# A change to a kernel

A Trainium2 kernel in raw Bass. Each change is traced through the code before it is run; then its result is given, and at the end why.

## The inputs

From the reference program:

~~~python
D_MODEL = 1024
BATCH = 1
SEQ = 256
DEPTH = 2
DEC_BATCH = 8
DEC_SEQ = 8
PAST_LEN = 1024
PAGE_SIZE = 128
N_META = 16
EPS = 1e-6
POOL_WINDOWS = (2, 4, 8, 16)
N_POOL_GROUPS = len(POOL_WINDOWS)
POOL_GROUP = D_MODEL // N_POOL_GROUPS
POOL_BUF = max(POOL_WINDOWS) - 1
N_HEADS = 16
Q_LORA = 384
KV_LORA = 256
QK_NOPE = 64
QK_ROPE = 32
V_HEAD = 64
ROPE_BASE = 10000.0
Q_BLOCK = 128
ATTN_SCALE = (QK_NOPE + QK_ROPE) ** -0.5
D_FF = 2816
N_EXPERTS = 8
TOP_K = 2
N_POOL_LAYERS = (DEPTH + 1) // 2
N_ATTN_LAYERS = DEPTH // 2
kernel_name = 'hybrid_pool_mla_moe_step'
~~~

The reference program's inputs, by name, type and shape:

~~~text
x_prompt: float32 [1, 256, 1024]
x_sample: float32 [8, 8, 1024]
cache_ckv: float32 [1, 81, 128, 256]
cache_kpe: float32 [1, 81, 128, 32]
state_pool: float32 [1, 8, 15, 1024]
page_table: int32 [8, 8]
meta_tokens: float32 [16, 1024]
g_mix: float32 [2, 1024]
g_ffn: float32 [2, 1024]
g_final: float32 [1024]
pool_w: float32 [1, 4, 256, 256]
pool_scale: float32 [1, 1024]
mla_w_in: float32 [1, 1024, 672]
mla_g_q: float32 [1, 384]
mla_g_kv: float32 [1, 256]
mla_w_uq: float32 [1, 384, 1536]
mla_w_uk: float32 [1, 256, 16, 64]
mla_w_uv: float32 [1, 256, 16, 64]
mla_w_o: float32 [1, 1024, 1024]
ffn_w_gate: float32 [1, 1024, 2816]
ffn_w_up: float32 [1, 1024, 2816]
ffn_w_down: float32 [1, 2816, 1024]
moe_w_router: float32 [1, 1024, 8]
moe_b_router: float32 [1, 8]
moe_w_gate: float32 [1, 8, 1024, 2816]
moe_w_up: float32 [1, 8, 1024, 2816]
moe_w_down: float32 [1, 8, 2816, 1024]
~~~

## The kernel

This version passes the check below. Parts that the changes do not touch are left out, as marked.

~~~python
from contextlib import ExitStack
import numpy as np
import concourse.bass as bass
from concourse import mybir
F32 = mybir.dt.float32
F32R = mybir.dt.float32r
BF16 = mybir.dt.bfloat16
I32 = mybir.dt.int32
ALU = mybir.AluOpType
ACT = mybir.ActivationFunctionType
AX = mybir.AxisListType
P = 128
D = 1024
KD = D // P
# ... lines 15 to 17 left out
T = SMP + TP
NT = 3
TT = T // NT
# ... lines 21 to 24 left out
QL, KL, NOPE, ROPE, VH = 384, 256, 64, 32, 64
HALF = ROPE // 2
# ... lines 27 to 33 left out
NE = 8
CAP = 128
MAXI = 2 * T // CAP + NE
NEG = -1e30
LOW = -3e38
CW = 256
NC = FF // CW
UNIT = KD * CW
# ... lines 42 to 47 left out
KB = [(0, 128), (128, 128), (256, 16)]
TAIL, T0 = 32, TP - 32
GROUP = P // TAIL
AU = [u for g in range(H // GROUP) for u in [("tail", g)] + [("head", h) for h in range(GROUP * g, GROUP * g + GROUP)]]
# ... lines 52 to 58 stand in the diff
    COL[_k] = (NCOL, NCOL + _w)
    NCOL += _w
for _k, _w in _WP:
    COL[_k] = (NPOOL, NPOOL + _w)
    NPOOL += _w
def shape_constants():
    c, pooling = np.zeros((P, NCOL), np.float32), np.zeros((P, NPOOL), np.float32)
    def put(name, a):
        (pooling if name[0] == "p" and name != "part" else c)[:a.shape[0], COL[name][0]:COL[name][1]] = a.reshape(a.shape[0], -1)
    put("ident", np.eye(P))
    put("upper", np.triu(np.ones((TT, TT)), 1))
    put("iota", np.tile(np.arange(P), (P, 1)))
    put("part", np.arange(P)[:, None])
    r = np.arange(P)[:, None]
    put("mask", np.where(np.arange(2 * P)[None] <= P + r, 0.0, NEG))
    put("maskt", np.where(np.arange(TP)[None] <= T0 + r % TAIL, 0.0, NEG))
    put("maskd", np.where(np.arange(NS)[None] <= r % NS, 0.0, NEG))
    pos = np.concatenate([np.tile(PAST + np.arange(NS), NB), np.arange(TP)]).astype(np.float32)
    freqs = (np.float32(1) / np.float32(10000.0) ** (np.arange(HALF, dtype=np.float32) * np.float32(2.0 / ROPE))).astype(np.float32)
# ... lines 78 to 84 stand in the diff
        return ((a[:, None] <= b[None]) & (a[:, None] > b[None] - w)) / n - (a[:, None] == b[None])
    m0, m1 = np.zeros((2, TT, 4, TT))
    tail, state = np.zeros((TT, 4, 16)), np.zeros((NB * BUF, 4, SMP))
    first = TT - SMP
    for g, w in enumerate(WINDOWS):
        m0[SMP:, g, SMP:] = band(np.arange(first), np.arange(first), w)
        s = np.arange(NS)
        one = ((s[:, None] <= s[None]) & (s[:, None] > s[None] - w)) / w - (s[:, None] == s[None])
        old = (np.arange(BUF)[:, None] - BUF > s[None] - w) / w
# ... lines 94 to 105 left out
def program(nc, a, o):
    ctx = ExitStack()
    top = [16640]
    def place(name, shape, dtype, off=None):
        n = 4 * int(np.prod(shape[1:]))
        if off is None:
            off = top[0]
            top[0] += (n + 31) // 32 * 32
        return nc.alloc_sbuf_tensor_at(name, shape, dtype, offset=off)
    X = place("X", [TT, NT, D], F32)
    H_OFF = top[0]
    HN = place("HN", [TT, NT, D], F32)
    HT_OFF = top[0]
    HT = place("HT", [P, KD, T], F32)
    CN = place("CN", [P, NCOL], F32)
    SCR_OFF = top[0]
    SCR = place("SCR", [P, D], F32)
    G_OFF = top[0]
    G = [place(f"G{i}", [TT, D], F32) for i in range(3)]
    GQ = place("GQ", [TT, QL], F32)
    GKV = place("GKV", [TT, KL], F32)
    SS = place("SS", [TT, 32], F32)
    RS = place("RS", [TT, 32], F32)
    ZB = place("ZB", [1, 512], BF16)
# ... lines 130 to 133 left out
    WR = place("WR", [P, KD, NE], F32)
    BR = place("BR", [TT, NE], F32)
    NHALF = place("NHALF", [TT, 2], F32)
    A = top[0]
# ... lines 138 to 174 left out
    S2 = get.cur[0]
# ... lines 176 to 189 left out
    KVN = get("KVN", [TT, NT, KV])
    CKT = get("CKT", [P, 2, T])
    KPT = get("KPT", [QH, T])
    PR = place("PR", [TT, NT, PROJ], F32, H_OFF)
    CQT = place("CQT", [P, 3, T], F32, H_OFF + 8064)
    OT = place("OT", [P, KD, T], F32, HT_OFF)
# ... lines 196 to 201 left out
    WO = place("WO", [P, KD, D], F32, S5)
# ... lines 203 to 218 left out
    ATL = [place("ATL0", [P, 2, CAP], F32R, H_OFF + 10240), get("ATL1", [P, 2, CAP], F32R)]
    YH = place("YH", [P, D], F32R, G_OFF)
    YL = place("YL", [P, D], F32R, G_OFF + 4096)
    SEL = place("SEL", [TT, NT, CAP], F32R, HT_OFF)
    G1 = place("G1", [P, T], F32, HT_OFF + 1536)
    G2 = place("G2", [P, T], F32, HT_OFF + 2880)
    W1 = place("W1", [P, T], F32, HT_OFF + 4224)
    W2 = place("W2", [P, T], F32, HT_OFF + 5568)
    SWH = place("SWH", [P, T], F32R, HT_OFF + 6912)
    SWL = place("SWL", [P, T], F32R, HT_OFF + 8256)
    T1 = place("T1", [P, T], F32, SCR_OFF)
    T2 = place("T2", [P, T], F32, SCR_OFF + 1344)
# ... lines 231 to 241 stand in the diff
    PS = ctx.enter_context(nc.psum_tensor("PS", [P, 8, 512], F32))
    def sem(name):
        return ctx.enter_context(nc.semaphore(name))
    def cn(name, rows=P):
        return (CP if name in dict(_WP) else CN)[0:rows, COL[name][0]:COL[name][1]]
    ident = cn("ident")
    x_in, consts_in, gains_in = sem("x_in"), sem("consts_in"), sem("gains_in")
    gain1_in, gain4_in, smallgains_in = sem("gain1_in"), sem("gain4_in"), sem("smallgains_in")
    gain3_in = sem("gain3_in")
    pool_in = sem("pool_in")
    gu_in = [sem(f"gu_in{i}") for i in range(RING_D)]
    dn_in = [sem(f"dn_in{i}") for i in range(RING_D)]
    raw_in = [sem(f"raw_in{i}") for i in range(RING)]
    unit_high, unit_low, unit_used = sem("unit_high"), sem("unit_low"), sem("unit_used")
    win_in, wuq_in, wuk_in, wuv_in, wo_in = (sem(n) for n in ("win_in", "wuq_in", "wuk_in", "wuv_in", "wo_in"))
    cache_in = [sem(f"cache_in{i}") for i in range(3)]
    pages_in, knew_in, router_in = sem("pages_in"), sem("knew_in"), sem("router_in")
    squares = [sem(f"squares{i}") for i in range(5)]
    normed = [sem(f"normed{i}") for i in range(5)]
    turned = {i: sem(f"turned{i}") for i in (1, 2, 3)}
    turned_act = {i: sem(f"turned_act{i}") for i in (1, 2, 3)}
    turned_dve = {i: sem(f"turned_dve{i}") for i in (1, 2, 3)}
    pool_mm, pool_act, pool_dve, pool_y, pool_out = (sem(n) for n in ("pool_mm", "pool_act", "pool_dve", "pool_y", "pool_out"))
    x_pooled, x_dense, x_mixed, x_added = (sem(n) for n in ("x_pooled", "x_dense", "x_mixed", "x_added"))
    gate_mm, silu_done, act_made, act_high, act_low = (
        sem(n) for n in ("gate_mm", "silu_done", "act_made", "act_high", "act_low"))
    stored = sem("stored")
    dve_step = sem("dve_step")
    act_step = sem("act_step")
    inverse_root, inverse_root_qk = [sem(f"inverse_root{i}") for i in range(5)], sem("inverse_root_qk")
    pool_step = sem("pool_step")
# ... lines 273 to 275 left out
        def link(ins):
            n[0] += 1
            ins.then_inc(s, 1)
            eng.wait_ge(s, base + n[0])
        link.n = n
        return link
    proj_mm, proj_out = sem("proj_mm"), sem("proj_out")
    sq_q = sem("sq_q")
    latent_ready, cq_ready = sem("latent_ready"), sem("cq_ready")
    lat_t, lat_e = sem("lat_t"), sem("lat_e")
    q_mm, q_ev, q_rot, qt_t, qt_act, qt_dve = (sem(n) for n in ("q_mm", "q_ev", "q_rot", "qt_t", "qt_act", "qt_dve"))
    k_mm, k_ev, kpe_copied, v_mm, v_ev, uk_t, uk_ev, ql_mm, ql_ev, qp_copied = (
        sem(n) for n in ("k_mm", "k_ev", "kpe_copied", "v_mm", "v_ev", "uk_t", "uk_ev", "ql_mm", "ql_ev", "qp_copied"))
    s_mm, s_nm, s_exp, s_norm, s_pt, s_ptc, s_o, s_oc = (
        sem(n) for n in ("s_mm", "s_nm", "s_exp", "s_norm", "s_pt", "s_ptc", "s_o", "s_oc"))
    d_ct, d_cte_act, d_cte_dve, d_s, d_nm, d_exp, d_pt, d_ptc_act, d_ptc_dve, d_o, d_ol, d_olt, d_olc = (
# ... lines 292 to 299 stand in the diff
    item_step = sem("item_step")
    diag_made = sem("diag_made")
    def load_dense(sp, c, slot):
        cols = slice(c * CW, (c + 1) * CW)
        if c >= RING_D:
            sp.wait_ge(unit_used, 3 * (c - RING_D) + 2)
        for g, w in enumerate(("ffn_w_gate", "ffn_w_up")):
            sp.dma_start(PAIR[slot][:, :, g, :], a[w][0, :, cols].rearrange("(k p) f -> p k f", p=P)).then_inc(gu_in[slot], 16)
        if c >= RING_D:
            sp.wait_ge(unit_used, 3 * (c - RING_D) + 3)
        sp.dma_start(RAW[3 * slot + 2][:, :].rearrange("p (j d) -> p j d", d=D),
                     a["ffn_w_down"][0, cols, :].rearrange("(j p) d -> p j d", p=P)).then_inc(dn_in[slot], 16)
    def load_unit(sp, e, n):
        (c, u), slot = UNITS[n], n % RING
        cols, one = slice(c * CW, (c + 1) * CW), bass.ds(e, 1)
# ... lines 315 to 333 left out
    def _(sp):
        sp.dma_start(X[0:SMP, 0, :], a["x_sample"].rearrange("b s d -> (b s) d")).then_inc(x_in, 16)
        sp.dma_start(X[SMP:SMP + META, 0, :], a["meta_tokens"]).then_inc(x_in, 16)
        sp.dma_start(X[SMP + META:TT, 0, :], a["x_prompt"][0, 0:TT - SMP - META, :]).then_inc(x_in, 16)
# ... lines 338 to 352 left out
        sp.dma_start(WR[:, :, :], a["moe_w_router"][0].rearrange("(k p) n -> p k n", p=P)).then_inc(router_in, 16)
        sp.dma_start(BR[:, :], a["moe_b_router"][0:1, :].partition_broadcast(TT)).then_inc(router_in, 16)
        sp.wait_ge(x_pooled, NT)
        sp.dma_start(G[0][:, :], a["g_mix"][1:2, :].partition_broadcast(TT)).then_inc(gain1_in, 16)
# ... lines 357 to 362 left out
        sp.dma_start(G[2][:, :], a["g_ffn"][1:2, :].partition_broadcast(TT)).then_inc(gain3_in, 16)
# ... lines 364 to 383 left out
        sp.wait_ge(qp_copied, 1)
        sp.dma_start(WO[:, :, :], a["mla_w_o"][0].rearrange("(k p) n -> p k n", p=P)).then_inc(wo_in, 16)
        for b in range(3, NB):
            sp.wait_ge(d_o, b - 2)
# ... lines 388 to 393 stand in the diff
        def load_rest(e, j):
            for n in range(RING, NU):
                sp.wait_ge(unit_used, NU * (j + 1) + n - RING + 1)
                load_unit(sp, e, n)
        sp.wait_ge(items_known, 2)
        before_last = sp.value_load(NI[0:1, 1:2], min_val=1, max_val=MAXI - 1)
        with sp.Fori(0, before_last) as j:
            e = sp.value_load(EI[0:1, bass.ds(j, 1)], min_val=0, max_val=NE - 1)
            e_next = sp.value_load(EI[0:1, 1:MAXI][:, bass.ds(j, 1)], min_val=0, max_val=NE - 1)
# ... lines 403 to 409 left out
    def _(pool):
        count = [0]
        def store(dst, src):
            count[0] += 16
            pool.dma_start(dst, src).then_inc(stored, 16)
        nc.gpsimd.memset(NHALF[:, :], -0.5).then_inc(pool_step, 1)
        pool.wait_ge(pool_step, 1)
        steps = [1]
        def inverse_roots(i, step, width, done):
            cols = slice(i, i + step * (width - 1) + 1, step)
            steps[0] += 1
            nc.gpsimd.tensor_scalar(RS[:, cols], SS[:, cols], EPS, None, ALU.add).then_inc(pool_step, 1)
            pool.wait_ge(pool_step, steps[0])
            nc.gpsimd.tensor_tensor(RS[:, cols], RS[:, cols], NHALF[:, 0:width], ALU.pow).then_inc(done, 1)
        def roots_of(n):
            for t in range(NT):
                pool.wait_ge(squares[n], t + 1)
                inverse_roots(3 * n + t, 1, 1, inverse_root[n])
        roots_of(0)
        pool.wait_ge(normed[0], NT)
        pool.dma_start(o["pool_prompt"][0, 0], HN[TT - BUF:TT, 2, :]).then_inc(pool_out, 16)
        for b in range(NB):
            pool.dma_start(o["pool_sample"][0, b, BUF - NS:BUF, :], HN[b * NS:(b + 1) * NS, 0, :]).then_inc(pool_out, 16)
# ... lines 433 to 460 left out
    def _(act):
        link = linker(act, act_step)
        def squares_of(n, ready):
            for t in range(NT):
                ready(t)
                if t:
                    act.wait_ge(squares[n], t)
                nc.scalar.activation(SCR[0:TT, :], X[:, t, :], ACT.Square, scale=1 / 32,
                                     accum_out=SS[:, 3 * n + t:3 * n + t + 1]).then_inc(squares[n], 1)
        def turn_out(n, dst):
            for d in range(1, KD, 2):
                act.wait_ge(turned[n], d + 1)
                nc.scalar.copy(dst[:, d, :], PS[:, d, 0:T]).then_inc(turned_act[n], 1)
# ... lines 474 to 507 left out
        for t in range(NT):
# ... lines 509 to 515 left out
            nc.scalar.activation(SCR[0:TT, 0:QL], PR[:, t, 0:QL], ACT.Square, scale=float(QL) ** -0.5,
                                 accum_out=SS[:, 15 + t:16 + t]).then_inc(sq_q, 1)
            act.wait_ge(sq_q, 2 * t + 1)
            nc.scalar.activation(SCR[0:TT, 0:KL], PR[:, t, QL:QL + KL], ACT.Square, scale=1 / 16,
                                 accum_out=SS[:, 18 + t:19 + t]).then_inc(sq_q, 1)
# ... lines 521 to 530 left out
        for h in range(H):
            for c in range(2):
                n = 2 * h + c
                if n % 4 == 3:
                    act.wait_ge(uk_t, n + 1)
                    src = PS[0:NOPE, 4 + n // 4 % 2, :].rearrange("p (i x) -> p i x", i=2)
# ... lines 537 to 541 left out
        def cache_out(b, g):
            act.wait_ge(d_ct, 6 * b + g + 1)
            part, half = g // 2, g % 2
            lo, hi = (NOPE, QH) if part == 2 else (0, P)
            nc.scalar.copy(CT[b % 2][lo:hi, part, half * 512:half * 512 + 512], PS[lo:hi, 3 + g % 2, :]).then_inc(d_cte_act, 1)
        for g in CTE_ACT:
            cache_out(0, g)
        for u in range(NAU + 2):
            if u < NAU:
# ... lines 551 to 553 left out
                for i, (lo, hi) in enumerate(parts):
                    nc.scalar.activation(probs[:, lo:hi], probs[:, lo:hi], ACT.Exp, scale=SCALE, bias=st[:, 2 + i:3 + i],
                                         accum_out=st[:, 4 + i:5 + i]).then_inc(s_exp, 2 // len(parts))
            if u >= 2:
                w = u - 2
                act.wait_ge(s_pt, w + 1)
                if AU[w][0] == "head":
                    nc.scalar.copy(PPT[w % 2][:, :], PS[:, 3 + w % 2, 0:384]).then_inc(s_ptc, 2)
                else:
                    nc.scalar.copy(PPT[w % 2][:, 0:256], PS[:, 3 + w % 2, 0:256]).then_inc(s_ptc, 1)
                    nc.scalar.copy(PPT[w % 2][0:16, 256:384], PS[0:16, 3 + w % 2, 256:384]).then_inc(s_ptc, 1)
        for b in range(NB):
# ... lines 566 to 569 left out
            nc.scalar.activation(PD[:, 0:PAST], PS[:, 0:2, :].rearrange("p b n -> p (b n)"), ACT.Exp, scale=SCALE,
                                 bias=DS[:, 3:4], accum_out=DS[:, 4:5]).then_inc(d_exp, 1)
            nc.scalar.activation(PD[:, PAST:PAST + NS], DM[:, :], ACT.Exp, scale=SCALE,
                                 bias=DS[:, 3:4], accum_out=DS[:, 5:6]).then_inc(d_exp, 1)
            act.wait_ge(d_pt, 3 * b + 1)
            nc.scalar.copy(PDT[:, 0:4, :].rearrange("p a q -> p (a q)"), PS[:, 5, :]).then_inc(d_ptc_act, 1)
            if b + 1 < NB:
                cache_out(b + 1, 5)
            if b:
                latent_out(b - 1)
        latent_out(NB - 1)
# ... lines 581 to 596 stand in the diff
                nc.scalar.copy(XN[:, half * 512:(half + 1) * 512], PS[:, 6 + half, :]).then_inc(i_n, 1)
        def tokens_high(m):
            for g in range(2):
                act.wait_ge(i_xt, 2 * m + g + 1)
                nc.scalar.copy(XH[:, 4 * g:4 * g + 4, :].rearrange("p k c -> p (k c)"), PS[:, turned_bank(g), :]).then_inc(i_xh, 1)
        def sums_out(used):
            act.wait_ge(unit_used, used)
# ... lines 604 to 617 stand in the diff
            for c in range(NC):
                act.wait_ge(unit_used, NU * (j + 1) + UNITS.index((c, 1)) + 1)
                if c:
                    act.wait_ge(i_a, NC * j + c)
                nc.scalar.activation(EG[:, :], PS[:, c % 3, 0:CW], ACT.Silu).then_inc(i_sg, 1)
                if c >= 1:
                    act.wait_ge(i_t, NC * j + c)
# ... lines 625 to 631 stand in the diff
        act.wait_ge(x_added, (n_items + 1) * (2 * NT))
        squares_of(4, lambda t: None)
    @block.vector
    def _(dve):
        link = linker(dve, dve_step)
        V_ = nc.vector
        link(V_.memset(ZB[:, :], 0.0))
        def norm(n, gain):
            for t in range(NT):
                i = 3 * n + t
                dve.wait_ge(inverse_root[n], t + 1)
                V_.scalar_tensor_tensor(out=HN[:, t, :], in0=X[:, t, :], scalar=RS[:, i:i + 1], in1=gain,
                                        op0=ALU.mult, op1=ALU.mult).then_inc(normed[n], 1)
        def turn_out(n, dst):
            for d in range(0, KD, 2):
                dve.wait_ge(turned[n], d + 1)
                V_.tensor_copy(dst[:, d, :], PS[:, d, 0:T]).then_inc(turned_dve[n], 1)
        def split_low(dst, src, high, n):
            dve.wait_ge(unit_high, n + 1)
            V_.tensor_tensor(dst, src, high.bitcast(F32), ALU.subtract).then_inc(unit_low, 1)
# ... lines 652 to 656 left out
        for t in range(NT):
            for half in range(2):
                dve.wait_ge(pool_y, 2 * t + half + 1)
                cols = slice(half * 512, half * 512 + 512)
# ... lines 661 to 697 left out
        for t in range(NT):
            for half in range(2):
                cols = slice(half * 512, half * 512 + 512)
# ... lines 701 to 709 left out
        cos = cn("cos", TT).rearrange("p (t f) -> p t f", t=NT)
        sin = cn("sin", TT).rearrange("p (t f) -> p t f", t=NT)
# ... lines 712 to 767 left out
        def cache_out(b, g):
            dve.wait_ge(d_ct, 6 * b + g + 1)
            part, half = g // 2, g % 2
# ... lines 771 to 774 left out
        for u in range(NAU + 4):
            if u < NAU:
# ... lines 777 to 784 left out
                V_.tensor_scalar(st[:, 2:2 + len(parts)], st[:, 0:len(parts)], -SCALE, None, ALU.mult).then_inc(s_nm, 1)
# ... lines 786 to 794 left out
            if u - 4 in PAIR_DONE:
                p = PAIR_DONE[u - 4]
                dve.wait_ge(s_o, u - 3)
                V_.tensor_copy(OT[:, p, SMP:T], PS[:, 5 + p % 3, 0:TP]).then_inc(s_oc, 1)
        def latent_output(b):
            dve.wait_ge(d_o, b + 1)
            V_.tensor_scalar(OL[:, :], PS[:, 7, 0:KL], DS[:, 7:8], None, ALU.mult).then_inc(d_ol, 1)
        for b in range(NB):
# ... lines 803 to 808 left out
            V_.tensor_scalar(DS[:, 3:4], DS[:, 2:3], -SCALE, None, ALU.mult).then_inc(d_nm, 1)
# ... lines 810 to 813 left out
            link(V_.tensor_tensor(DS[:, 6:7], DS[:, 4:5], DS[:, 5:6], ALU.add))
            link(V_.reciprocal(DS[:, 7:8], DS[:, 6:7]))
            dve.wait_ge(d_pt, 3 * b + 2)
            V_.tensor_copy(PDT[:, 4:8, :].rearrange("p a q -> p (a q)"), PS[:, 6, :]).then_inc(d_ptc_dve, 1)
            dve.wait_ge(d_pt, 3 * b + 3)
            V_.tensor_copy(PDT[0:NS, 8, :], PS[0:NS, 2, P:2 * P]).then_inc(d_ptc_dve, 1)
# ... lines 820 to 906 stand in the diff
            lk(V_.tensor_scalar(TS[:, :], cn("iota", TT), RC[:, 8, t:t + 1], None, ALU.is_equal))
            V_.scalar_tensor_tensor(out=SEL[:, t, :], in0=cn("iota", TT), scalar=RC[:, 9, t:t + 1], in1=TS[:, :],
                                    op0=ALU.is_equal, op1=ALU.add).then_inc(i_sel, 1)
            if t == NT - 1:
                dve.wait_ge(i_sel, NT * m + NT)
                lk(V_.tensor_scalar(RC[:, 8:10, :], RC[:, 8:10, :], -float(CAP), None, ALU.add))
        def way_back(lk, step):
            if step == 0:
                lk(V_.scalar_tensor_tensor(out=T1[:, :], in0=G1[:, :], scalar=PJ[:, :], in1=W1[:, :],
                                           op0=ALU.is_equal, op1=ALU.mult))
                lk(V_.scalar_tensor_tensor(out=T2[:, :], in0=G2[:, :], scalar=PJ[:, :], in1=W2[:, :],
                                           op0=ALU.is_equal, op1=ALU.mult))
# ... lines 919 to 921 left out
            else:
                lk(V_.tensor_copy(SWH[:, :], T1[:, :]))
                V_.tensor_tensor(SWL[:, :], T1[:, :], SWH[:, :].bitcast(F32), ALU.subtract).then_inc(i_sw, 1)
        def tokens_low(m):
            for g in range(2):
                dve.wait_ge(i_xh, 2 * m + g + 1)
                V_.tensor_tensor(XL[:, 4 * g:4 * g + 4, :].rearrange("p k c -> p (k c)"), PS[:, turned_bank(g), :],
                                 XH[:, 4 * g:4 * g + 4, :].rearrange("p k c -> p (k c)").bitcast(F32),
                                 ALU.subtract).then_inc(i_xl, 1)
        def sums_low(m):
            dve.wait_ge(i_yh, m + 1)
            V_.tensor_tensor(YL[:, :], PS[:, 4:6, :].rearrange("p b n -> p (b n)"), YH[:, :].bitcast(F32),
                             ALU.subtract).then_inc(i_yl, 1)
        def add_outputs(m, t):
            for half in range(2):
                n = 2 * t + half
                cols = slice(half * 512, half * 512 + 512)
                dve.wait_ge(i_o, 6 * m + n + 1)
                V_.tensor_tensor(X[:, t, cols], X[:, t, cols], PS[0:TT, out_bank(n), :], ALU.add).then_inc(x_added, 1)
        def act_low_part(c, j):
            dve.wait_ge(i_ath, NC * j + c + 1)
            V_.tensor_tensor(ATL[c % 2][:, :, :].rearrange("p k c -> p (k c)"), PS[:, 3, 0:CW],
# ... lines 944 to 949 stand in the diff
        n_items = dve.value_load(NI[0:1, 0:1], min_val=1, max_val=MAXI)
        with dve.Fori(0, n_items) as j:
            ilink = linker(dve, item_step, j * (NT + 6))
# ... lines 953 to 960 left out
            for c in range(NC):
# ... lines 962 to 964 left out
                V_.tensor_tensor(EA[:, :], EG[:, :], PS[:, c % 3, CW:2 * CW], ALU.mult).then_inc(i_a, 1)
# ... lines 966 to 989 left out
    def _(pe):
        mm = nc.tensor.matmul
        def turn(n):
            for d in range(KD):
                for t in range(NT):
                    if d == 0:
                        pe.wait_ge(normed[n], t + 1)
                    ins = nc.tensor.transpose(PS[:, d, t * TT:(t + 1) * TT], HN[:, t, d * P:(d + 1) * P],
                                              ident[0:TT, 0:TT])
                ins.then_inc(turned[n], 1)
# ... lines 1000 to 1009 left out
        for d in range(KD):
            g, cols = d // 2, slice(d * P, (d + 1) * P)
            for t in range(NT):
                mm(PS[:, d, t * TT:(t + 1) * TT], HN[:, t, cols], pm[min(t, 1)][:, g, :], start=(t == 0), stop=False,
                   skip_group_check=True)
            for t in range(NT - 1):
                mm(PS[:, d, (t + 1) * TT:(t + 1) * TT + 16], HN[:, t, cols], tail[:, g, :], start=False, stop=False,
                   skip_group_check=True)
            mm(PS[:, d, 0:SMP], ST[:, cols], state[:, g, :], start=False, stop=True,
               skip_group_check=True).then_inc(pool_mm, 1)
# ... lines 1020 to 1035 left out
        def dense_step(c, q):
# ... lines 1037 to 1048 left out
            for j in range(2):
                pe.wait_ge(act_low, 2 * q + j + 1)
                for t in range(NT):
                    for n in range(2):
                        cols = slice(j * D + n * 512, j * D + n * 512 + 512)
# ... lines 1054 to 1074 left out
        for n in range(6):
            rows = QH if n == 5 else P
            for t in range(NT):
                src = PR[:, t, n * P:(n + 1) * P] if n < 3 else KVN[:, t, (n - 3) * P:(n - 2) * P] if n < 5 \
# ... lines 1079 to 1135 left out
        def turn_cache(b, g):
            part, half = g // 2, g % 2
# ... lines 1138 to 1207 left out
        for b in range(NB):
# ... lines 1209 to 1231 left out
            nc.tensor.transpose(PS[0:NS, 2, P:2 * P], PD[:, PAST:PAST + NS], ident).then_inc(d_pt, 1)
# ... lines 1233 to 1239 left out
            for i in range(NPG):
                mm(PS[:, 7, 0:KL], PDT[:, i, :], CC[b % 3][:, i, 0:KL], start=(i == 0), stop=False)
            mm(PS[:, 7, 0:KL], PDT[0:NS, NPG, :], KNEW[:, b, :], start=False, stop=True).then_inc(d_o, 1)
# ... lines 1243 to 1245 left out
        for h in range(H):
            lo = h % 2 * VH
            for c in range(2):
                ins = mm(PS[lo:lo + VH, h // 8, (h // 2 % 4) * SMP:(h // 2 % 4 + 1) * SMP],
                         WUV[:, c, h * VH:(h + 1) * VH], OLT[:, c, h, :], start=(c == 0), stop=(c == 1),
                         skip_group_check=True)
            if h % 8 == 7:
# ... lines 1253 to 1286 stand in the diff
                for t in range(NT):
                    for src in (HNH, HNL):
                        ins = mm(PS[:, 6 + half, :], SEL[:, t, :], src[:, t, half * 512:(half + 1) * 512],
                                 start=(t == 0 and src is HNH), stop=(t == NT - 1 and src is HNL))
                ins.then_inc(i_g, 1)
        def turn_tokens(m):
            for g in range(2):
                pe.wait_ge(i_n, 2 * m + g + 1)
                for d in range(4):
                    ins = nc.tensor.transpose(PS[:, turned_bank(g), d * CAP:(d + 1) * CAP],
                                              XN[:, (4 * g + d) * P:(4 * g + d + 1) * P], ident)
                ins.then_inc(i_xt, 1)
        def send_back(m, t):
# ... lines 1300 to 1302 left out
            for half in range(2):
                n = 2 * t + half
                if n >= 2:
                    pe.wait_ge(x_added, 6 * m + n - 1)
# ... lines 1307 to 1320 stand in the diff
                    n = UNITS.index((c, u))
                    pe.wait_ge(unit_low, NU * (j + 1) + n + 1)
                    for k in range(KD // 2):
                        kk = u * KD // 2 + k
                        cols = slice(k * 2 * CW, (k + 1) * 2 * CW)
                        ins = three(PS[:, c % 3, :], XH[:, kk, :], XL[:, kk, :], UH[n % HIGH][:, cols],
                                    LOW_[n % RING][:, cols], kk == 0, kk == KD - 1)
# ... lines 1328 to 1335 left out
            def down(c):
# ... lines 1337 to 1339 left out
                for i in range(CW // P):
                    for h in range(2):
                        cols = slice(i * D + h * 512, i * D + h * 512 + 512)
# ... lines 1343 to 1358 left out
            turn_tokens(j + 1)
            down(NC - 1)
        for t in range(NT):
            send_back(n_items, t)
    ctx.close()
def q_bank(t, i):
    return (3 * t + i) % 8
CTE_ACT, CTE_DVE = (0, 1, 5), (2, 3, 4)
def splits_after(c):
# ... lines 1368 to 1373 stand in the diff
    return 6 + n % 2
_INS = ["x_prompt", "x_sample", "cache_ckv", "cache_kpe", "state_pool", "page_table", "meta_tokens",
        "g_mix", "g_ffn", "g_final", "pool_w", "pool_scale",
        "mla_w_in", "mla_g_q", "mla_g_kv", "mla_w_uq", "mla_w_uk", "mla_w_uv", "mla_w_o",
# ... lines 1378 to 1397 left out
~~~

## The check

Each version is built for the chip and then run in the instruction-level simulator with its race detector on. The run must end, and the outputs must be finite and agree with the reference within bounds. A version can fail by a data race, a semaphore race, a deadlock, NaN or inf, wrong values, a read of memory that it has not written, or a refusal by the build. The simulator fills memory that was never written with NaN and refuses most reads of bytes that still belong to an earlier tile.

## Change 1, to the kernel above

~~~diff
--- before.py
+++ after.py
@@ -52,7 +52,7 @@
 NAU = len(AU)
 PAIR_DONE = {AU.index(("head", 2 * p + 1)): p for p in range(H // 2)}
 _W = [("ident", 128), ("upper", TT), ("iota", 128), ("part", 1), ("mask", 2 * P), ("maskt", TP), ("maskd", NS),
-      ("cos", NT * HALF), ("sin", NT * HALF), ("eidx", NE), ("items", MAXI)]
+      ("cos", NT * HALF), ("sin", NT * HALF), ("ridx", NE), ("tri", NE * NE), ("steps", NE * NT), ("items", MAXI)]
 _WP = [("pm0", 4 * TT), ("pm1", 4 * TT), ("ptail", 4 * 16), ("pstate", 4 * SMP)]
 COL, NCOL, NPOOL = {}, 0, 0
 for _k, _w in _W:
@@ -78,7 +78,11 @@
     ang = (pos[:, None] * freqs[None]).astype(np.float32).reshape(NT, TT, HALF).swapaxes(0, 1)
     put("cos", np.cos(ang))
     put("sin", np.sin(ang))
-    put("eidx", np.tile(np.arange(NE), (P, 1)))
+    put("ridx", np.tile(NE - np.arange(NE), (P, 1)))
+    put("tri", np.tile(np.tril(np.ones((NE, NE))).reshape(1, -1), (P, 1)))
+    steps = np.tile(CAP * np.arange(NT), (NE, 1))
+    steps[0, 0] = -1
+    put("steps", np.tile(steps.reshape(1, -1), (P, 1)))
     put("items", np.tile(np.arange(MAXI), (P, 1)))
     def band(a, b, w):
         n = np.minimum(b[None] + 1, w)
@@ -231,11 +235,15 @@
     TS = place("TS", [TT, CAP], F32, SCR_OFF + 2688)
     RT = place("RT", [TT, 10, NT, NE], F32, G_OFF)
     RC = get("RC", [TT, 12, NT])
-    TO = place("TO", [P, 6, NE], F32, G_OFF + 1024)
+    TO = place("TO", [P, 4, NE], F32, G_OFF + 1024)
     IE = place("IE", [1, MAXI, NE], F32, G_OFF + 1216)
     EF = place("EF", [1, MAXI], F32, G_OFF + 1664)
-    DG = place("DG", [TT, TT], F32, G_OFF + 1728)
+    FL = place("FL", [P, NE, NT], F32, G_OFF + 1728)
+    TR = place("TR", [P, NE, NE], F32, G_OFF + 1824)
     ONE = place("ONE", [TT, P], F32, G_OFF + 2176)
+    DG = [place(f"DG{i}", [TT, NT, TT], F32, off)
+          for i, off in enumerate((SCR_OFF, SCR_OFF + 1344, SCR_OFF + 2688, G_OFF + 2688))]
+    HT3 = place("HT3", [P, KD, T], F32, S2 + 12288)
     EI = get("EI", [1, MAXI], I32)
     NI = get("NI", [1, 2], I32)
     PJ = get("PJ", [P, 1])
@@ -292,8 +300,8 @@
         sem(n) for n in ("d_ct", "d_cte_act", "d_cte_dve", "d_s", "d_nm", "d_exp", "d_pt", "d_ptc_act",
                          "d_ptc_dve", "d_o", "d_ol", "d_olt", "d_olc"))
     do_mm, do_ev, wo_mm = sem("do_mm"), sem("do_ev"), sem("wo_mm")
-    r_mm, r_cnt_mm, r_dve, r_act, r_bce, items_known = (
-        sem(n) for n in ("r_mm", "r_cnt_mm", "r_dve", "r_act", "r_bce", "items_known"))
+    r_mm, r_cnt_mm, r_dve, r_act, items_known = (
+        sem(n) for n in ("r_mm", "r_cnt_mm", "r_dve", "r_act", "items_known"))
     hn_high, hn_low = sem("hn_high"), sem("hn_low")
     i_sel, i_g, i_n, i_xt, i_xh, i_xl, i_sg, i_a, i_t, i_ath, i_atl, i_yh, i_yl, i_sw, i_o = (
         sem(n) for n in ("i_sel", "i_g", "i_n", "i_xt", "i_xh", "i_xl", "i_sg", "i_a", "i_t", "i_ath", "i_atl", "i_yh", "i_yl", "i_sw", "i_o"))
@@ -388,6 +396,8 @@
             load_cache(b)
         sp.wait_ge(wo_mm, 2 * NT)
         for n in range(RING):
+            if 4 * UNIT * (n + 1) > S2 + 12288 - A and 4 * UNIT * n <= S2 + 12288 - A:
+                sp.wait_ge(r_mm, 1)
             load_unit(sp, 0, n)
         sp.wait_ge(normed[3], NT)
         sp.dma_start(G[2][:, :], a["g_final"].rearrange("(a d) -> a d", a=1).partition_broadcast(TT)).then_inc(gain4_in, 16)
@@ -581,16 +591,29 @@
         for g in range(2):
             act.wait_ge(do_mm, g + 1)
             nc.scalar.copy(OT[:, 4 * g:4 * g + 4, 0:SMP], PS[:, g, 0:4 * SMP].rearrange("p (k t) -> p k t", k=4)).then_inc(do_ev, 1)
-        squares_of(3, lambda t: act.wait_ge(x_mixed, t + 1))
-        turn_out(3, HT)
-        for t in range(NT):
+        def square(t):
+            act.wait_ge(x_mixed, 2 * t + 2)
+            nc.scalar.activation(SCR[0:TT, :], X[:, t, :], ACT.Square, scale=1 / 32,
+                                 accum_out=SS[:, 9 + t:10 + t]).then_inc(squares[3], 1)
+            act.wait_ge(squares[3], t + 1)
+        def high_tokens(t):
             act.wait_ge(normed[3], t + 1)
             nc.scalar.copy(HNH[:, t, :], HN[:, t, :]).then_inc(hn_high, 1)
+        def turned_out(t):
+            act.wait_ge(turned[3], 2 * t + 1)
+            nc.scalar.copy(HT3[:, 0:4, t * TT:(t + 1) * TT], PS[:, 0, 0:4 * TT].rearrange("p (d t) -> p d t", d=4))\
+              .then_inc(turned_act[3], 1)
+        square(0)
+        high_tokens(0)
+        square(1)
+        turned_out(0)
+        high_tokens(1)
+        turned_out(1)
+        square(2)
+        turned_out(2)
+        high_tokens(2)
         act.wait_ge(r_dve, 1)
         nc.scalar.activation(RC[:, 6:8, :], RC[:, 4:6, :], ACT.Exp).then_inc(r_act, 1)
-        for i in range(4):
-            act.wait_ge(r_cnt_mm, 1 + NT * (i + 1))
-            nc.scalar.copy((G1, G2, W1, W2)[i][:, :], PS[:, 4 + i, 0:T]).then_inc(r_bce, 1)
         def tokens_in(m):
             for half in range(2):
                 act.wait_ge(i_g, 2 * m + half + 1)
@@ -604,14 +627,15 @@
             nc.scalar.copy(YH[:, :], PS[:, 4:6, :].rearrange("p b n -> p (b n)")).then_inc(i_yh, 1)
         act.wait_ge(items_known, 2)
         n_items = act.value_load(NI[0:1, 0:1], min_val=1, max_val=MAXI)
-        tokens_in(0)
         with act.Fori(0, n_items) as j:
             def split(n):
                 split_high(UH[n % HIGH][:, :], RAW[n % RING][:, :], NU * (j + 1) + n, raw_in[n % RING],
                            32 * (NU // RING * j + n // RING + 1))
             split(0)
+            tokens_in(j)
             tokens_high(j)
             split(1)
+            act.wait_ge(r_cnt_mm, 5)
             sums_out(NU * (j + 1))
             split(2)
             split(3)
@@ -625,7 +649,6 @@
                     nc.scalar.copy(ATH[(c - 1) % 2][:, :, :].rearrange("p k c -> p (k c)"), PS[:, 3, 0:CW]).then_inc(i_ath, 1)
                 for n in splits_after(c):
                     split(n)
-            tokens_in(j + 1)
             act.wait_ge(i_t, NC * j + NC)
             nc.scalar.copy(ATH[(NC - 1) % 2][:, :, :].rearrange("p k c -> p (k c)"), PS[:, 3, 0:CW]).then_inc(i_ath, 1)
         sums_out(NU * (n_items + 1))
@@ -820,87 +843,81 @@
             if b + 1 < NB:
                 cache_out(b + 1, 4)
         latent_output(NB - 1)
-        for t in range(NT):
-            for half in range(2):
-                cols = slice(half * 512, half * 512 + 512)
-                dve.wait_ge(wo_mm, 2 * t + half + 1)
-                ins = V_.tensor_tensor(X[:, t, cols], X[:, t, cols], PS[0:TT, 2 + 2 * t + half, :], ALU.add)
-                if half == 0:
-                    link(ins)
-            ins.then_inc(x_mixed, 1)
-            dve.wait_ge(x_mixed, t + 1)
-        dve.wait_ge(gain3_in, 16)
-        norm(3, G[2][:, :])
-        turn_out(3, HT)
-        dve.wait_ge(stored, 16 * (2 + 2 * NT))
-        for t in range(NT):
+        def mix_in(t, half):
+            cols = slice(half * 512, half * 512 + 512)
+            dve.wait_ge(wo_mm, 2 * t + half + 1)
+            V_.tensor_tensor(X[:, t, cols], X[:, t, cols], PS[0:TT, 2 + 2 * t + half, :], ALU.add).then_inc(x_mixed, 1)
+        def norm_tile(t):
+            dve.wait_ge(inverse_root[3], t + 1)
+            V_.scalar_tensor_tensor(out=HN[:, t, :], in0=X[:, t, :], scalar=RS[:, 9 + t:10 + t], in1=G[2][:, :],
+                                    op0=ALU.mult, op1=ALU.mult).then_inc(normed[3], 1)
+        def turned_out(t):
+            dve.wait_ge(turned[3], 2 * t + 2)
+            V_.tensor_copy(HT3[:, 4:8, t * TT:(t + 1) * TT], PS[:, 1, 0:4 * TT].rearrange("p (d t) -> p d t", d=4))\
+              .then_inc(turned_dve[3], 1)
+        def low_tokens(t):
             dve.wait_ge(hn_high, t + 1)
             V_.tensor_tensor(HNL[:, t, :], HN[:, t, :], HNH[:, t, :].bitcast(F32), ALU.subtract).then_inc(hn_low, 1)
+        dve.wait_ge(gain3_in, 16)
+        dve.wait_ge(stored, 16 * (2 + 2 * NT))
+        mix_in(0, 0)
+        mix_in(0, 1)
+        norm_tile(0)
+        mix_in(1, 0)
+        mix_in(1, 1)
+        turned_out(0)
+        norm_tile(1)
+        low_tokens(0)
+        mix_in(2, 0)
+        turned_out(1)
+        low_tokens(1)
+        mix_in(2, 1)
+        norm_tile(2)
+        turned_out(2)
+        low_tokens(2)
         def rt(i):
             return RT[:, i, :, :]
         def rc(i):
             return RC[:, i, :]
         def wide(x):
             return x.unsqueeze(2).to_broadcast([TT, NT, NE])
-        eidx = cn("eidx", TT).unsqueeze(1).to_broadcast([TT, NT, NE])
+        logits = PS[0:TT, 2, 0:NT * NE].rearrange("p (t e) -> p t e", t=NT)
+        hots = RT[:, 2:4, :, :]
+        ridx = cn("ridx", TT).unsqueeze(1).to_broadcast([TT, NT, NE])
         link(V_.memset(ONE[:, :], 1.0))
+        dve.wait_ge(router_in, 32)
         dve.wait_ge(r_mm, 1)
-        link(V_.tensor_copy(rt(0), PS[0:TT, 0, 0:NT * NE].rearrange("p (t e) -> p t e", t=NT)))
-        dve.wait_ge(router_in, 32)
-        link(V_.tensor_tensor(rt(1), rt(0), BR[:, :].unsqueeze(1).to_broadcast([TT, NT, NE]), ALU.add))
-        def one_hot_of_max(src, dst, c):
-            link(V_.tensor_reduce(rc(c), src, AX.X, ALU.max))
-            link(V_.tensor_tensor(rt(6), src, wide(rc(c)), ALU.is_equal))
-            link(V_.tensor_scalar(rt(6), rt(6), -float(NE), float(NE), ALU.mult, ALU.add))
-            link(V_.tensor_tensor(rt(6), rt(6), eidx, ALU.add))
-            link(V_.tensor_reduce(rc(c + 1), rt(6), AX.X, ALU.min))
-            link(V_.tensor_tensor(dst, eidx, wide(rc(c + 1)), ALU.is_equal))
-        one_hot_of_max(rt(1), rt(3), 0)
-        link(V_.scalar_tensor_tensor(out=rt(4), in0=rt(3), scalar=LOW, in1=rt(1), op0=ALU.mult, op1=ALU.add))
-        one_hot_of_max(rt(4), rt(5), 2)
-        for i, hot in ((8, 3), (9, 5)):
-            link(V_.tensor_tensor(rt(6), rt(0), rt(hot), ALU.mult))
-            link(V_.tensor_reduce(rc(i), rt(6), AX.X, ALU.add))
-        link(V_.tensor_tensor(rc(10), rc(8), rc(9), ALU.max))
-        link(V_.tensor_tensor(rc(4), rc(8), rc(10), ALU.subtract))
-        V_.tensor_tensor(rc(5), rc(9), rc(10), ALU.subtract).then_inc(r_dve, 1)
-        V_.tensor_tensor(rt(8), rt(3), rt(5), ALU.add).then_inc(diag_made, 1)
-        dve.wait_ge(r_act, 1)
-        link(V_.tensor_tensor(rc(10), rc(6), rc(7), ALU.add))
-        link(V_.reciprocal(rc(11), rc(10)))
-        link(V_.tensor_tensor(rc(6), rc(6), rc(11), ALU.mult))
-        link(V_.tensor_tensor(rc(7), rc(7), rc(11), ALU.mult))
+        link(V_.tensor_tensor(rt(1), logits, BR[:, :].unsqueeze(1).to_broadcast([TT, NT, NE]), ALU.add))
+        def one_hot_of_max(src, dst):
+            link(V_.tensor_reduce(rc(0), src, AX.X, ALU.max))
+            link(V_.tensor_tensor(rt(6), src, wide(rc(0)), ALU.is_equal))
+            link(V_.tensor_tensor(rt(6), rt(6), ridx, ALU.mult))
+            link(V_.tensor_reduce(rc(1), rt(6), AX.X, ALU.max))
+            link(V_.tensor_tensor(dst, rt(6), wide(rc(1)), ALU.is_equal))
+        one_hot_of_max(rt(1), rt(2))
+        link(V_.scalar_tensor_tensor(out=rt(4), in0=rt(2), scalar=LOW, in1=rt(1), op0=ALU.mult, op1=ALU.add))
+        one_hot_of_max(rt(4), rt(3))
+        V_.tensor_tensor(rt(8), rt(2), rt(3), ALU.add).then_inc(diag_made, 1)
+        def pick(src, dst):
+            for i in range(2):
+                ins = V_.tensor_tensor(RT[:, 6 + i, :, :], src, hots[:, i, :, :], ALU.mult)
+            link(ins)
+            link(V_.tensor_reduce(dst, RT[:, 6:8, :, :], AX.X, ALU.add))
+        pick(logits, RC[:, 2:4, :])
+        link(V_.tensor_tensor(rc(0), rc(2), rc(3), ALU.max))
+        V_.tensor_tensor(RC[:, 4:6, :], RC[:, 2:4, :], RC[:, 0:1, :].to_broadcast([TT, 2, NT]), ALU.subtract).then_inc(r_dve, 1)
         dve.wait_ge(r_cnt_mm, 1)
-        link(V_.tensor_copy(rt(9), PS[0:TT, 1, 0:NT * NE].rearrange("p (t e) -> p t e", t=NT)))
-        link(V_.tensor_copy(TO[:, 0, :], PS[:, 2, 0:NE]))
-        link(V_.tensor_scalar(TO[:, 1, :], TO[:, 0, :], 0.0, None, ALU.is_gt))
-        for m in range(1, NT):
-            link(V_.scalar_tensor_tensor(out=TO[:, 1, :], in0=TO[:, 0, :], scalar=float(m * CAP), in1=TO[:, 1, :],
-                                         op0=ALU.is_gt, op1=ALU.add))
-        link(V_.tensor_scalar(TO[:, 1, 0:1], TO[:, 1, 0:1], 1.0, None, ALU.max))
-        link(V_.tensor_copy(TO[:, 2, :], TO[:, 1, :]))
-        for e in range(1, NE):
-            link(V_.tensor_tensor(TO[:, 2, e:e + 1], TO[:, 2, e:e + 1], TO[:, 2, e - 1:e], ALU.add))
+        link(V_.tensor_tensor(FL[:, :, :], PS[:, 3, 64:64 + NE].unsqueeze(2).to_broadcast([P, NE, NT]),
+                              cn("steps").rearrange("p (e m) -> p e m", e=NE), ALU.is_gt))
+        link(V_.tensor_reduce(TO[:, 1, :], FL[:, :, :], AX.X, ALU.add))
+        link(V_.tensor_tensor(TR[:, :, :], TO[:, 1:2, :].to_broadcast([P, NE, NE]),
+                              cn("tri").rearrange("p (e f) -> p e f", e=NE), ALU.mult))
+        link(V_.tensor_reduce(TO[:, 2, :], TR[:, :, :], AX.X, ALU.add))
         link(V_.tensor_tensor(TO[:, 3, :], TO[:, 2, :], TO[:, 1, :], ALU.subtract))
-        V_.tensor_scalar(NI[0:1, 1:2], TO[0:1, 2, NE - 1:NE], -1.0, None, ALU.add)
-        V_.tensor_copy(NI[0:1, 0:1], TO[0:1, 2, NE - 1:NE]).then_inc(items_known, 1)
-        link(V_.tensor_tensor(IE[:, :, :], CN[0:1, COL["items"][0]:COL["items"][1]].unsqueeze(2).to_broadcast([1, MAXI, NE]),
-                              TO[0:1, 2:3, :].to_broadcast([1, MAXI, NE]), ALU.is_ge))
-        link(V_.tensor_reduce(EF[:, :], IE[:, :, :], AX.X, ALU.add))
-        V_.tensor_scalar(EI[:, :], EF[:, :], float(NE - 1), None, ALU.min).then_inc(items_known, 1)
-        link(V_.tensor_scalar(TO[:, 4, :], TO[:, 3, :], float(CAP), None, ALU.mult))
-        link(V_.tensor_tensor(rt(9), rt(9), TO[0:TT, 4:5, :].to_broadcast([TT, NT, NE]), ALU.add))
-        for i, hot in ((8, 3), (9, 5)):
-            link(V_.tensor_tensor(rt(6), rt(9), rt(hot), ALU.mult))
-            link(V_.tensor_reduce(rc(i), rt(6), AX.X, ALU.add))
-        for i, c in enumerate((8, 9, 6, 7)):
-            for t in range(NT):
-                n = NT * i + t
-                if n:
-                    dve.wait_ge(r_cnt_mm, 1 + n)
-                V_.tensor_scalar(DG[:, :], ident[0:TT, 0:TT], RC[:, c, t:t + 1], None, ALU.mult).then_inc(diag_made, 1)
-        dve.wait_ge(r_bce, 4)
-        link(V_.tensor_copy(PJ[:, :], cn("part")))
+        link(V_.scalar_tensor_tensor(out=rt(9), in0=TO[0:TT, 3:4, :].to_broadcast([TT, NT, NE]), scalar=float(CAP),
+                                     in1=PS[0:TT, 3, 0:NT * NE].rearrange("p (t e) -> p t e", t=NT), op0=ALU.mult, op1=ALU.add))
+        pick(rt(9), RC[:, 8:10, :])
+        link(V_.tensor_copy(RC[:, 2:4, :], RC[:, 8:10, :]))
         def select(lk, m, t):
             if not (isinstance(m, int) and t == 0):
                 dve.wait_ge(i_sel, NT * m + t)
@@ -944,6 +961,23 @@
                              ATH[c % 2][:, :, :].rearrange("p k c -> p (k c)").bitcast(F32), ALU.subtract).then_inc(i_atl, 1)
         for t in range(NT):
             select(link, 0, t)
+        V_.tensor_scalar(NI[0:1, 1:2], TO[0:1, 2, NE - 1:NE], -1.0, None, ALU.add)
+        V_.tensor_copy(NI[0:1, 0:1], TO[0:1, 2, NE - 1:NE]).then_inc(items_known, 1)
+        link(V_.tensor_tensor(IE[:, :, :], CN[0:1, COL["items"][0]:COL["items"][1]].unsqueeze(2).to_broadcast([1, MAXI, NE]),
+                              TO[0:1, 2:3, :].to_broadcast([1, MAXI, NE]), ALU.is_ge))
+        link(V_.tensor_reduce(EF[:, :], IE[:, :, :], AX.X, ALU.add))
+        V_.tensor_scalar(EI[:, :], EF[:, :], float(NE - 1), None, ALU.min).then_inc(items_known, 1)
+        dve.wait_ge(r_act, 1)
+        link(V_.tensor_tensor(rc(10), rc(6), rc(7), ALU.add))
+        link(V_.reciprocal(rc(11), rc(10)))
+        link(V_.tensor_tensor(RC[:, 6:8, :], RC[:, 6:8, :], RC[:, 11:12, :].to_broadcast([TT, 2, NT]), ALU.mult))
+        for i, c in enumerate((2, 3, 6, 7)):
+            V_.tensor_tensor(DG[i][:, :, :], ident[0:TT, 0:TT].unsqueeze(1).to_broadcast([TT, NT, TT]),
+                             RC[:, c, :].unsqueeze(2).to_broadcast([TT, NT, TT]), ALU.mult).then_inc(diag_made, 1)
+        for i in range(4):
+            dve.wait_ge(r_cnt_mm, 2 + i)
+            link(V_.tensor_copy((G1, G2, W1, W2)[i][:, :], PS[:, spread_bank(i), 0:T]))
+        link(V_.tensor_copy(PJ[:, :], cn("part")))
         V_.tensor_scalar(SWH[:, :], W1[:, :], 0.0, None, ALU.mult)
         V_.tensor_scalar(SWL[:, :], W1[:, :], 0.0, None, ALU.mult).then_inc(i_sw, 1)
         dve.wait_ge(items_known, 2)
@@ -1253,34 +1287,45 @@
                 ins.then_inc(do_mm, 1)
         pe.wait_ge(do_ev, 2)
         pe.wait_ge(wo_in, 16)
-        for t in range(NT):
+        def project_out(t, half):
+            for k in range(KD):
+                ins = mm(PS[0:TT, 2 + 2 * t + half, :], OT[:, k, t * TT:(t + 1) * TT],
+                         WO[:, k, half * 512:(half + 1) * 512], start=(k == 0), stop=(k == KD - 1))
+            ins.then_inc(wo_mm, 1)
+        def route_tile(t):
+            pe.wait_ge(normed[3], t + 1)
+            if t:
+                pe.wait_ge(turned_act[3], t)
+                pe.wait_ge(turned_dve[3], t)
+            for d in range(KD):
+                ins = nc.tensor.transpose(PS[:, d // 4, d % 4 * TT:(d % 4 + 1) * TT], HN[:, t, d * P:(d + 1) * P],
+                                          ident[0:TT, 0:TT])
+                if d % 4 == 3:
+                    ins.then_inc(turned[3], 1)
+            pe.wait_ge(turned_act[3], t + 1)
+            pe.wait_ge(turned_dve[3], t + 1)
+            for k in range(KD):
+                ins = mm(PS[0:TT, 2, t * NE:(t + 1) * NE], HT3[:, k, t * TT:(t + 1) * TT], WR[:, k, :],
+                         start=(k == 0), stop=(k == KD - 1), skip_group_check=True)
+            if t == NT - 1:
+                ins.then_inc(r_mm, 1)
+        pe.wait_ge(router_in, 32)
+        for t in range(2):
             for half in range(2):
-                for k in range(KD):
-                    ins = mm(PS[0:TT, 2 + 2 * t + half, :], OT[:, k, t * TT:(t + 1) * TT],
-                             WO[:, k, half * 512:(half + 1) * 512], start=(k == 0), stop=(k == KD - 1))
-                ins.then_inc(wo_mm, 1)
-        pe.wait_ge(x_mixed, NT)
-        turn(3)
-        pe.wait_ge(turned_act[3], KD // 2)
-        pe.wait_ge(turned_dve[3], KD // 2)
-        pe.wait_ge(router_in, 32)
-        for t in range(NT):
-            for k in range(KD):
-                ins = mm(PS[0:TT, 0, t * NE:(t + 1) * NE], HT[:, k, t * TT:(t + 1) * TT], WR[:, k, :],
-                         start=(k == 0), stop=(k == KD - 1))
-        ins.then_inc(r_mm, 1)
+                project_out(t, half)
+        route_tile(0)
+        project_out(2, 0)
+        route_tile(1)
+        project_out(2, 1)
+        route_tile(2)
         pe.wait_ge(diag_made, 1)
         for t in range(NT):
             for s in range(t + 1):
-                mm(PS[0:TT, 1, t * NE:(t + 1) * NE], ONE[:, 0:TT] if s < t else cn("upper", TT), RT[:, 8, s, :],
+                mm(PS[0:TT, 3, t * NE:(t + 1) * NE], ONE[:, 0:TT] if s < t else cn("upper", TT), RT[:, 8, s, :],
                    start=(s == 0), stop=(s == t))
         for s in range(NT):
-            ins = mm(PS[:, 2, 0:NE], ONE[:, :], RT[:, 8, s, :], start=(s == 0), stop=(s == NT - 1))
+            ins = mm(PS[:, 3, 64:64 + NE], ONE[:, :], RT[:, 8, s, :], start=(s == 0), stop=(s == NT - 1))
         ins.then_inc(r_cnt_mm, 1)
-        for i in range(4):
-            for t in range(NT):
-                pe.wait_ge(diag_made, 2 + NT * i + t)
-                mm(PS[:, 4 + i, t * TT:(t + 1) * TT], ONE[:, :], DG[:, :], start=True, stop=True).then_inc(r_cnt_mm, 1)
         def gather(m):
             pe.wait_ge(i_sel, NT * m + NT)
             for half in range(2):
@@ -1307,14 +1352,22 @@
                 cols = slice(half * 512, half * 512 + 512)
                 three(PS[0:TT, out_bank(n), :], SWH[:, t * TT:(t + 1) * TT], SWL[:, t * TT:(t + 1) * TT],
                       YH[:, cols], YL[:, cols], True, True).then_inc(i_o, 1)
-        pe.wait_ge(r_bce, 4)
+        def spread(i):
+            pe.wait_ge(diag_made, 2 + i)
+            for t in range(NT):
+                ins = mm(PS[:, spread_bank(i), t * TT:(t + 1) * TT], ONE[:, :], DG[i][:, t, :], start=True, stop=True)
+            ins.then_inc(r_cnt_mm, 1)
+        for n in range(2):
+            mm(PS[:, 4 + n, :], ZB[0:1, 0:P], ZB[0:1, 0:512], start=True, stop=True, skip_group_check=True)
         pe.wait_ge(hn_low, NT)
+        gather(0)
+        spread(0)
+        spread(1)
+        turn_tokens(0)
+        spread(2)
+        spread(3)
         pe.wait_ge(items_known, 2)
         n_items = pe.value_load(NI[0:1, 0:1], min_val=1, max_val=MAXI)
-        for n in range(2):
-            mm(PS[:, 4 + n, :], ZB[0:1, 0:P], ZB[0:1, 0:512], start=True, stop=True, skip_group_check=True)
-        gather(0)
-        turn_tokens(0)
         with pe.Fori(0, n_items) as j:
             def gate_up(c):
                 for u in range(2):
@@ -1368,6 +1421,8 @@
     def last(c):
         return min(UNITS.index((c, 1)) + 2, NU - 1)
     return range(last(c) + 1, (last(c + 1) if c < NC - 1 else NU - 1) + 1)
+def spread_bank(i):
+    return (1, 3, 6, 7)[i]
 def turned_bank(g):
     return (2, 0)[g]
 def out_bank(n):
~~~

### Trace

1. Hunks in order.
- Constants: `eidx` becomes `ridx`, plus `tri` (64) and `steps` (24).
- Buffers: TO shrinks. FL, TR, four DG tiles and HT3 (S2+12288) are placed.
- Semaphores: `r_bce` is dropped.
- SP: an `r_mm` wait inside the first RING unit loads.
- ACT: per-tile `square`, `high_tokens`, `turned_out`. The copies of G1..W2 are removed. `tokens_in(0)` before the loop and `tokens_in(j + 1)` at its end are removed, and `tokens_in(j)` is put near its top. `act.wait_ge(r_cnt_mm, 5)` is added.
- DVE: tiled mixing, new routing arithmetic, DG and spread copies after `select`.
- PE: `project_out`/`route_tile` interleaved, counts in bank 3, spreads in banks 1, 3, 6, 7, gather(0) and turn_tokens(0) among them.

2. Space under G_OFF. T = 64+272 = 336, TT = 112, MAXI = 5+8 = 13. RT ends at 960, TO 1024..1152, IE 1216..1632, EF 1664..1716, FL 1728..1824, TR 1824..2080, ONE 2176..2688, DG3 2688..4032. YL starts at 4096. There is no overlap among these, but the whole range overlaps YH. YH is written in `sums_out`, behind `act.wait_ge(r_cnt_mm, 5)`, when PE has finished with ONE and DG3.

3. SCR aliases. DG0..DG2 lie at 0, 1344 and 2688, and TS shares 2688. Does DG2 overwrite TS while it is read? The last `select` does `dve.wait_ge(i_sel, NT * m + NT)`, which covers the TS reader. T1/T2 are written in the loop, after DVE waited `r_cnt_mm` 2..5. ACT's last Square on SCR before its loop precedes `inverse_root[3]` = 3, awaited in `norm_tile(2)`.

4. Tile pipeline. DVE incs `x_mixed` twice per tile, and ACT waits 2, 4, 6.
- t=0: normed 1 opens PE `route_tile(0)`, after wo_mm 4. Transposes fill banks 0 and 1. ACT does square(1) on x_mixed 4, which DVE supplies before its `turned_out(0)`. ACT then copies bank 0 and DVE bank 1.
- t=1: `project_out(2, 0)` gives wo_mm 5, and DVE does norm_tile(1), mix_in(2,0), turned_out(1). PE waits turned 1 before overwriting and 2 before routing.
- t=2: wo_mm 6, x_mixed 6, square(2), normed 3, turned 6.

No cycle appears. Router logits go to bank 2, which `mix_in(0, 0)` had read before normed 1.

5. HT3, HNH and HNL are now written while OT and WO may still be read. OT is at HT_OFF and WO at S5. The lines placing S2, S5, HNH and HNL are left out, so overlap cannot be judged. SP's test picks the first 8192-byte unit crossing HT3's start, and later units queue behind that wait. The `stored` wait moved ahead of mixing; the Pool queue lines that issue those stores are also left out.

6. Routing arithmetic. `ridx` is 8..1, the non-maximum entries become 0, and the max picks the lowest index on a tie, as the old minimum did. `steps` holds 0, 128, 256, with -1 for expert 0, so expert 0 gets at least one item and the others ceil(count/128). `tri` row e sums experts 0..e. TO3 is the exclusive sum, and rt(9) = 128*TO3 + rank. Each DVE op has at most one PSUM tensor. In `pick` only the second product is linked; the VectorE queue is strict FIFO by the Trainium skill's PSUM page, and both products precede that increment. The positions are copied to RC 2:4 before `select` subtracts CAP from RC 8:10. The values hold.

7. Spreads. `diag_made` is 1 for rt(8), then 2..5 for DG0..3. PE waits 2+i. Bank 1's last DVE read is behind turned_dve 3. Bank 3's last read (rt(9)) precedes DG1. Banks 6 and 7 hold gather(0), and `turn_tokens(0)` waits i_n 1 and 2, so ACT has read both before spread(2) and spread(3). The first `tokens_in` sits inside ACT's loop behind items_known 2, which DVE raises before the DG tiles. DVE then waits r_cnt_mm 4 and 5, which PE supplies after i_n 2. Startup therefore progresses.

8. Does the moved `tokens_in` still match PE's item numbering? PE's loop body ends with `turn_tokens(j + 1)` and `down(NC - 1)`, untouched by the diff. `turn_tokens(m)` does `pe.wait_ge(i_n, 2 * m + g + 1)`. Only `tokens_in` raises i_n, by 2 per call.
- Before: one call ahead of the loop and n_items in it, 2*n_items + 2 in total. PE's last need is m = n_items, g = 1: also 2*n_items + 2.
- After: only `tokens_in(j)` for j = 0..n_items-1, 2*n_items in total.

9. Trips of the new loop.
- j=0: PE's pre-loop turn used i_n 2. At its end PE wants i_n 3 and 4. ACT gives those at the top of its trip 1, after its last ATH copy and split(0). The hidden wait in `split_high` cannot be checked, but UH slot 0's earlier unit appears to be used by then.
- Middle trip j: the same, PE waits 2j+3 and ACT's trip j+1 provides it.
- Last trip j = n-1: PE waits i_n 2n+1, with i_n at 2n. ACT leaves the loop.

10. Might ACT issue the missing call after the loop? The hunk shows `sums_out(NU * (n_items + 1))` directly after it, then `act.wait_ge(x_added, (n_items + 1) * (2 * NT))` and `squares_of(4, ...)`. There is no `tokens_in(n_items)`. `sums_out` waits unit_used NU*(n+1), whose last increment belongs to PE's final `down(NC - 1)`, queued behind the blocked `turn_tokens(n_items)`. PE waits for i_n, which ACT will never raise, and ACT waits for PE. Even n_items = 1 meets this: PE wants 3, i_n stays at 2.

11. Weighing. The unseen placements of HT3 and HNH could hide an overlap, which would be met earlier, but nothing printed shows one. The shortage of i_n in the last trip holds on every schedule and for every item count. The forecast is a hang at the last item, with PE in `turn_tokens(j + 1)` and ACT in the final `sums_out`.

Verdict before the run: it deadlocks (chance of passing: 4 in 100).

### Result

The version deadlocked.

~~~text
DeadlockException: Deadlock detected!
simulate(): machine quiescent with 21 timeline(s) still parked — deadlock:
  core 0 I-1412: parked on SemWait { wait: SyncWait { sync_type: semaphore, id: 143, ant_name: Some("squares4"), wait_mode: sem_ge_imm, wait_value: Some(1), wait_reg: None }, receive_overhead_ns: 35 }
  core 0 I-2267: parked on SemWait { wait: SyncWait { sync_type: semaphore, id: 127, ant_name: Some("unit_used"), wait_mode: sem_ge_reg, wait_value: None, wait_reg: Some("Activation_tmp_2264") }, receive_overhead_ns: 8 }
  core 0 I-3547: parked on SemWait { wait: SyncWait { sync_type: semaphore, id: 247, ant_name: Some("i_yh"), wait_mode: sem_ge_reg, wait_value: None, wait_reg: Some("DVE_tmp_3544") }, receive_overhead_ns: 7 }
  core 0 I-6394: parked on SemWait { wait: SyncWait { sync_type: semaphore, id: 238, ant_name: Some("i_n"), wait_mode: sem_ge_reg, wait_value: None, wait_reg: Some("PE_tmp_6391") }, receive_overhead_ns: 29 }
[cut]
~~~

## Trying a fix

Steps 8 to 10 found it: PE's parked `i_n` wait is the last `turn_tokens(j + 1)`, ACT's `unit_used` wait the final `sums_out`. The message is cut. Two more `i_n` increments are owed, from `tokens_in(n_items)` before `sums_out`, which keeps the moved in-loop call.

~~~diff
--- before.py
+++ after.py
@@ -652,4 +652,5 @@
             act.wait_ge(i_t, NC * j + NC)
             nc.scalar.copy(ATH[(NC - 1) % 2][:, :, :].rearrange("p k c -> p (k c)"), PS[:, 3, 0:CW]).then_inc(i_ath, 1)
+        tokens_in(n_items)
         sums_out(NU * (n_items + 1))
         act.wait_ge(x_added, (n_items + 1) * (2 * NT))
~~~

The added call brings `i_n` to 2 * n_items + 2, what PE's last turn needs. Its `i_g` waits are met by the gather that precedes that turn, and `XN` is free because the last `tokens_high` waited for both groups of `i_xt`. PE then reaches `down(NC - 1)` and raises the final `unit_used`. The risk left is a wrong value or a race in the drain that the hang hid; the earlier phases ran without a reported race. Chance of passing: 88 in 100.

The patched version passed the check.

The patched version passed in the simulator, which confirms the count of `i_n`; it was not run on a chip. The patch cures the fault and keeps `tokens_in(j)` near the top of the trip. Restoring the calls ahead of the loop and at its end would also balance the count, but give up that move. The forecast guessed at left-out lines for the gather before PE's last turn and for `down` raising `unit_used`.

## Why change 1 failed

The deciding rule is the code's own semaphore arithmetic: a wait for at least a count needs all the increments it asks for, and the waiting engine must not stand ahead of what their producer waits for. Before the change, the call ahead of ACT's loop prepared item 0 and `tokens_in(j + 1)` stood near the end of each trip. ACT thus ran one item ahead, as PE does, and made n_items + 1 calls.

A chip's engines likewise meet only through semaphores, so these waits could never be met there: a hang (not run).

The trace in hindsight. Steps 8 to 10 decided it, and they hold. Step 5 rested on left-out placements of S2, S5, `HNH` and `HNL`, and on unseen stores; the patched version keeps them and passed, which settles those doubts for the simulator only. Step 9 guessed about UH slot 0, and step 10 took the last `unit_used` increment as belonging to `down(NC - 1)`, whose lines are left out; the runs agree with both. Startup, which step 7 expected to progress, does so: a call added only after ACT's loop was enough for the run to end.

To carry over. When a producer call moves from the end of a loop trip (for item j + 1) to the top (for item j), total its increments over the whole run and compare them with the consumer's last wait, including the one that runs an item past the end.
